# A change to a kernel

A Trainium2 kernel in raw Bass. Each change is traced through the code before it is run; then its result is given, and at the end why.

## The inputs

From the reference program:

~~~python
D_MODEL = 2048
BATCH = 1
SEQ = 512
DEPTH = 1
DEC_BATCH = 8
DEC_SEQ = 4
PAST_LEN = 1024
PAGE_SIZE = 128
N_HEADS = 8
N_KV_HEADS = 2
GQA = N_HEADS // N_KV_HEADS
HEAD_DIM = 128
ATTN_W = N_HEADS * HEAD_DIM
KV_W = N_KV_HEADS * HEAD_DIM
GATE_COLS = 3 * N_HEADS
BLOCK_CMP = 32
STRIDE_CMP = 16
CMP_HID = 256
SEL_BLOCK = 64
TOP_N = 16
WINDOW = 512
Q_BLOCK = 128
CONV_CH = D_MODEL - ATTN_W
CONV_W = 31
IN_COLS = ATTN_W + 6 * KV_W + GATE_COLS + 2 * CONV_CH
D_FF = 5632
FFN_CONV_W = 3
N_MEM = 256
MEM_HEADS = 4
MEM_HEAD_DIM = 128
MEM_W = MEM_HEADS * MEM_HEAD_DIM
ATTN_SCALE = HEAD_DIM ** -0.5
MEM_SCALE = MEM_HEAD_DIM ** -0.5
EPS = 1e-6
kernel_name = 'hymba_nsa_conformer_step'
~~~

The reference program's inputs, by name, type and shape:

~~~text
x_prompt: float32 [1, 512, 2048]
x_sample: float32 [8, 4, 2048]
cache_k_cmp: float32 [1, 80, 128, 2, 128]
cache_v_cmp: float32 [1, 80, 128, 2, 128]
cache_k_sel: float32 [1, 80, 128, 2, 128]
cache_v_sel: float32 [1, 80, 128, 2, 128]
cache_k_win: float32 [1, 8, 512, 2, 128]
cache_v_win: float32 [1, 8, 512, 2, 128]
state_conv: float32 [1, 8, 30, 1024]
state_ffn_conv: float32 [1, 8, 2, 5632]
cache_mem_k: float32 [1, 8, 256, 4, 128]
cache_mem_v: float32 [1, 8, 256, 4, 128]
page_table: int32 [8, 8]
mem_prompt: float32 [1, 256, 2048]
norm_mix_g: float32 [1, 2048]
w_in: float32 [1, 2048, 4632]
b_gate: float32 [1, 24]
cmp_k_pe: float32 [1, 32, 128]
cmp_k_w1: float32 [1, 4096, 256]
cmp_k_b1: float32 [1, 256]
cmp_k_w2: float32 [1, 256, 128]
cmp_v_pe: float32 [1, 32, 128]
cmp_v_w1: float32 [1, 4096, 256]
cmp_v_b1: float32 [1, 256]
cmp_v_w2: float32 [1, 256, 128]
conv_w: float32 [1, 31, 1024]
conv_b: float32 [1, 1024]
conv_ln_g: float32 [1, 1024]
conv_ln_b: float32 [1, 1024]
grp_norm_attn_g: float32 [1, 1024]
grp_norm_conv_g: float32 [1, 1024]
w_out: float32 [1, 2048, 2048]
norm_mem_g: float32 [1, 2048]
mem_norm_g: float32 [1, 2048]
w_mq: float32 [1, 2048, 512]
w_mk: float32 [1, 2048, 512]
w_mv: float32 [1, 2048, 512]
w_mo: float32 [1, 512, 2048]
norm_ffn_g: float32 [1, 2048]
w_ffn_gate: float32 [1, 2048, 5632]
w_ffn_up: float32 [1, 2048, 5632]
ffn_conv_w: float32 [1, 3, 5632]
ffn_conv_b: float32 [1, 5632]
w_ffn_down: float32 [1, 5632, 2048]
norm_final_g: float32 [2048]
~~~

## The kernel

This version passes the check below. Parts that the changes do not touch are left out, as marked.

~~~python
from contextlib import ExitStack
import numpy as np
import concourse.bass as bass
from concourse import mybir
F32 = mybir.dt.float32
I32 = mybir.dt.int32
ALU = mybir.AluOpType
ACT = mybir.ActivationFunctionType
AX_X = mybir.AxisListType.X
ds = bass.ds
P = 128
D = 2048
KT = D // P
SEQ = 512
NB, NT = 8, 4
SAMP = NB * NT
TOK = SEQ + SAMP
HALF = TOK // 2
QB = SEQ // P
HEADS, KV, GQA, DH = 8, 2, 4, 128
ATT = HEADS * DH
KVW = KV * DH
# ... lines 23 to 30 left out
NMEM, MH = 256, 4
MEMW = MH * DH
PAST, PAGE = 1024, 128
PAGES = PAST // PAGE
BLK, STR, HID = 32, 16, 256
HT = HID // P
CHUNKS = PAST // STR
NC_S = CHUNKS - 1
NC_P = SEQ // STR - 1
# ... lines 40 to 42 left out
SCALE = DH ** -0.5
# ... lines 44 to 46 left out
SEG = 4 * KV
# ... lines 48 to 53 left out
def constants():
# ... lines 55 to 71 left out
    at, cols = {}, 0
    for n, a in parts.items():
        at[n] = (cols, cols + a.shape[1])
# ... lines 75 to 80 left out
    def __init__(self, eng, sem, base=0):
        self.eng, self.sem, self.n = eng, sem, base
# ... lines 83 to 87 left out
    def step(self, ins):
        self.tick(ins)
        self.wait()
def hybrid_step(nc, A, O):
    _, CONST_AT, _ = constants()
    NCONST = max(b for _, b in CONST_AT.values())
    with ExitStack() as ctx:
        def sb(name, shape, dt=F32):
            return ctx.enter_context(nc.sbuf_tensor(name, shape, dt))
        def sem(name):
            return ctx.enter_context(nc.semaphore(name))
        XR = sb("xT_region_b", [P, 2 * KT * TOK + 32])
        XT = XR[:, 0:KT * TOK].rearrange("p (a b) -> p a b", a=KT)
        RB = XR[:, KT * TOK + 32:]
        SPILL = nc.dram_tensor("residual_spill", (P, KT * TOK), F32, kind="Internal").ap()
        RC = sb("region_c", [P, N_QKV * TOK])
        RF = sb("region_f", [P, KT * TOK])
# ... lines 105 to 122 left out
        PS = ctx.enter_context(nc.psum_tensor("ps", [P, 8, 512], F32))
# ... lines 124 to 132 left out
        def flat(t, off, *shape, rows=P):
            n = int(np.prod(shape))
            v = t[0:rows, off:off + n]
            names = "abcd"[:len(shape)]
            if len(shape) == 1:
                return v
            return v.rearrange(f"p ({' '.join(names)}) -> p {' '.join(names)}", **dict(zip(names, shape)))
# ... lines 140 to 161 left out
        PAIRS = SEG * CHUNKS // 2
# ... lines 163 to 191 left out
        s_used = [sem(f"slab_used{j}") for j in range(4)]
        s_ps = [sem(f"psum_pair_read{j}") for j in range(4)]
        s_tr = sem("transposed")
        s_te = [sem("turned_by_act"), sem("turned_by_dve")]
# ... lines 196 to 218 left out
        jobs, total = {}, 0
# ... lines 220 to 226 left out
        def end_of(name):
            names = list(jobs)
            k = names.index(name)
            return jobs[names[k + 1]] if k + 1 < len(names) else total
        def turned(eng, upto):
            for p in range(2):
                if (upto + 1 - p) // 2:
                    eng.wait_ge(s_te[p], (upto + 1 - p) // 2)
        SGR = {"glu": 0, "qkv": 4, "w1k": 9, "w1v": 10, "mk": 11, "mv": 12, "mq": 13, "mo": 14, "ffn": 15}
        PGR = {"glu": 0, "qkv": 4, "out": 9, "mq": 9, "mo": 10, "ffn": 14}
# ... lines 237 to 257 left out
        for step in range(8):
# ... lines 259 to 276 left out
        def bank(k):
            return PS[:, 6 + k % 2, :]
# ... lines 279 to 312 left out
        def page_job(step, kv):
            b, pg4 = divmod(step % 8, 2)
            at = (b * KV + kv) * (CHUNKS // 2) + pg4 * 16
            return [(KX[step // 8 % 2][:, :, :, at:at + 16], bank(PAGE_AT[step] + kv).rearrange("p (m e l) -> p l e m", e=2, l=STR))]
        def w2_job(p_, n):
            kind, half = divmod(p_, 2)
# ... lines 319 to 371 left out
        PCT = flat(RB, 7808, KV, P)
        IMP = flat(RB, 8064, KV, N_SEL)
        PEN = flat(RB, 8100, KV, 16)
        SEQL = flat(RB, 8140, KV, 2, 14)
        SOUT = flat(RB, 4352, 2, KVW)
# ... lines 377 to 394 left out
        MR = [flat(RB, 2048 * s, D) for s in range(2)]
        MSCR = flat(RB, 4096, D)
        MT = flat(RC, 0, KT, NMEM)
        KMT = flat(RC, 4096, 2, MEMW)
        VMT = flat(RC, 5120, 2, MEMW)
        KMD = flat(RC, 6144, MH, NMEM)
        QM = flat(RC, 7168, MH, TOK)
        PMB = [flat(RF, 1024 * s, MH, NMEM) for s in range(2)]
        PMT = [flat(RF, 2048 + 512 * s, 2, 2, P) for s in range(2)]
# ... lines 404 to 410 stand in the diff
        s_mst = sem("memory_rows_stored")
        s_msum = sem("memory_sums")
        s_mn = sem("memory_normed")
# ... lines 414 to 419 stand in the diff
        s_mpv = sem("memory_values")
        s_mov = sem("memory_out")
        s_qmp = sem("memory_q_placed")
        s_mop = sem("memory_out_product")
        s_mrt = sem("memory_root")
        s_smx = sem("sample_neg_max")
        s_kmr = [sem(f"memory_key_rows{k}") for k in range(2)]
        s_vmr = [sem(f"memory_value_rows{k}") for k in range(2)]
        AT = flat(RC, 0, 8, TOK)
# ... lines 429 to 434 left out
        HTS = [flat(RF, 2176 * s, 8, HALF) for s in range(3)]
        WS = [flat(RF, 6528, 1024), flat(RF, 7552, 1024), flat(VTF, 0, 1024)]
        OTS = [flat(RC, 4352 + 2176 * s, 8, HALF) for s in range(3)]
        OWS = [flat(RB, 6144, 1024), flat(RB, 7168, 1024), flat(VTF, 0, 1024)]
        EXF = EX[:, :, :].rearrange("p a b -> p (a b)")
        X1, U2, U3, U4 = EXF[:, 40:312], EXF[:, 312:584], EXF[:, 860:1132], EXF[:, 1132:1404]
        MX, NM, SUM, FAC = stat(3, 12), stat(3, 12), stat(3, 12), stat(3, 12)
        SMC, SMS, SMW = stat(KV), stat(KV, 3), stat(KV, 2)
        SNM, SSM, SFC = stat(6), stat(6), stat(6)
        SMN, SJM = stat(KV), stat(KV)
        MSQ, MRT, MRI = stat(2), stat(2), stat(2)
        MMX, MNM, MSU, MFC = stat(2, MH), stat(2, MH), stat(2, MH), stat(2, MH)
        FWT = [EX[:, s, 0:20] for s in range(2)]
        FR = flat(RF, 0, FF, rows=20)
        FSR = flat(RF, 0, FF, rows=18)
# ... lines 450 to 462 left out
        YR = [flat(RB, 2048 * s, D) for s in range(4)] + [flat(RC, 7616, D)]
        SQF = [flat(RF, FF, TOK), VTF[:, 1904:1904 + TOK]]
# ... lines 465 to 474 left out
        s_ya = sem("rows_scaled_by_act")
        s_yd = sem("rows_scaled_by_dve")
        s_yst = sem("rows_stored")
        def mem_job(k):
            if k < end_of("memr"):
                tt, m = divmod(k - jobs["memr"], 4)
                return [(MT[:, 4 * m:4 * m + 4, tt * P:(tt + 1) * P], bank(k).rearrange("p (a t) -> p a t", a=4))]
# ... lines 482 to 493 stand in the diff
                kv, gated = divmod(k - jobs["s_cmp"], 2)
                dst = PTS[0:NC_S, kv, 14, :] if gated else PCT[0:NC_S, kv, :]
                return [(dst, bank(k)[0:NC_S, 0:P])]
            if k < end_of("s_win"):
                b, kv = divmod(k - jobs["s_win"], 2)
                return [(KTS[0].rearrange("p (s k t) -> p s k t", s=2, k=2)[:, b % 2, kv, :], bank(k))]
            if k < end_of("s_sel"):
                r, h = divmod(k - jobs["s_sel"], 2)
                kv = r % 2
                return [(KTS[0].rearrange("p (k h t) -> p k h t", k=2, h=2)[:, kv, h, :], bank(k))]
            if k >= jobs["s_o"]:
                quarter, kv = divmod(k - jobs["s_o"], 2)
# ... lines 506 to 508 left out
            kv, m = divmod(k - jobs["s_p"], 4)
            dst = PTS[:, kv, 4 * m:4 * m + 4, :] if m < 2 else None
            src = bank(k).rearrange("p (a r) -> p a r", a=4)
            if m == 3:
                return [(PTS[0:SAMP, kv, 8, :], src[0:SAMP, 0]), (PTS[0:SAMP, kv, 13, :], src[0:SAMP, 1])]
# ... lines 514 to 522 left out
        def y_job(k):
            m, tt = divmod(k - jobs["y"], 5)
            n = P if tt < 4 else SAMP
# ... lines 526 to 547 left out
        def _(sp):
# ... lines 549 to 557 left out
            def glu_slabs(i, first=0, end=4):
                for j in range(first, end):
                    if type(i) is not int:
                        sp.wait_ge(s_used[j], i + SGR["glu"])
# ... lines 562 to 568 left out
            for k, kind in enumerate("kv"):
                sp.dma_start(CMPR[34 * k:34 * k + BLK, :], A[f"cmp_{kind}_pe"][0]).then_inc(s_rows, 16)
                sp.dma_start(CMPR[34 * k + BLK:34 * k + 34, :],
                             A[f"cmp_{kind}_b1"].rearrange("o (f p) -> (o f) p", p=P)).then_inc(s_rows, 16)
                sp.dma_start(W2[:, k, :, :], A[f"cmp_{kind}_w2"][0].rearrange("(f p) d -> p f d", p=P)).then_inc(s_w2, 16)
# ... lines 574 to 584 left out
            with sp.Fori(0, 5) as i:
                for j in range(4):
                    sp.wait_ge(s_used[j], i + SGR["qkv"])
# ... lines 588 to 593 left out
            def w1_slab(kind, j):
                sp.wait_ge(s_used[j], SGR["w1k"] + kind)
                w1 = A[f"cmp_{'kv'[kind]}_w1"][0].rearrange("(l p) f -> p l f", p=P)
                sp.dma_start(RING[:, j, :].rearrange("p (l f) -> p l f", l=8), w1[:, 8 * j:8 * j + 8, :]).then_inc(s_slab[j], 16)
            for step in range(32):
                p_, r = divmod(step, 8)
                b, pg4 = divmod(r, 2)
                kind, half = divmod(p_, 2)
                if step >= 2:
                    sp.wait_ge(s_tr, PAGE_AT[step - 2] + 2)
                for k in range(4):
                    at = (half * 4 + b) * PAGES + pg4 * 4 + k
                    page = sp.value_load(PTB[0:1, at:at + 1], min_val=0, max_val=79)
                    sp.dma_start(PGS[step % 2][:, k, :],
                                 A[f"cache_{'kv'[kind]}_cmp"][0][ds(page, 1)].rearrange("o t k d -> (o t) (k d)")).then_inc(s_pg[step % 2], 16)
# ... lines 609 to 640 left out
            turned(sp, end_of("s_o"))
# ... lines 642 to 656 left out
            for k, n in enumerate(("w_mk", "w_mv")):
                for j in range(4):
                    sp.wait_ge(s_used[j], SGR["mk"] + k)
                    sp.dma_start(RING[:, j, :].rearrange("p (t n) -> p t n", t=4),
                                 w_tiles(A[n][0])[:, 4 * j:4 * j + 4, :]).then_inc(s_slab[j], 16)
            for j in range(4):
                sp.wait_ge(s_used[j], SGR["mq"])
                sp.dma_start(RING[:, j, :].rearrange("p (t n) -> p t n", t=KT),
                             w_tiles(A["w_mq"][0])[:, :, j * P:(j + 1) * P]).then_inc(s_slab[j], 16)
            for j in range(4):
# ... lines 667 to 679 stand in the diff
            sp.wait_ge(s_mov, QB + 1)
            sp.dma_start(FR[0:16, :], A["state_ffn_conv"][0].rearrange("b t c -> (b t) c")).then_inc(s_fr, 16)
            sp.dma_start(FR[16:19, :], A["ffn_conv_w"][0]).then_inc(s_fr, 16)
            sp.dma_start(FR[19:20, :], A["ffn_conv_b"]).then_inc(s_fr, 16)
            w_gu = [w_tiles(A[n_][0]).rearrange("p (j m) n -> p j m n", j=2) for n_ in ("w_ffn_gate", "w_ffn_up")]
            w_dn = A["w_ffn_down"][0]
            for f0, n, gu, gd in ffn_plan:
                def load_gate_up(i, f0=f0, gu=gu):
                    for k in range(2):
                        for j in range(2):
                            if type(i) is int:
                                if k == 0 and j == 0:
                                    for r in range(4):
                                        sp.wait_ge(s_used[r], SGR["ffn"])
# ... lines 694 to 705 left out
            for tt in range(5):
                n = P if tt < 4 else SAMP
# ... lines 708 to 712 left out
        def _(pe):
            def tr_bank(k):
                if k >= 2:
                    pe.wait_ge(s_te[k % 2], k // 2)
            def turn(dst, src):
                n = src.shape[0]
                return pe.transpose(dst, src, IDENT[0:n, 0:n])
# ... lines 720 to 724 left out
            def groups(n, sg, pg, kts, width, rhs):
                def group(i):
                    for j in range(4):
                        pe.wait_ge(s_slab[j], i * 16 + 16 * (sg + 1))
                        if type(i) is not int:
                            pe.wait_ge(s_ps[j], i + pg)
                        w = RING[:, j, 0:kts * P].rearrange("p (t n) -> p t n", t=kts)
                        tile(j, kts, lambda kt: w[:, kt, :], rhs).then_inc(s_used[j], 1)
# ... lines 733 to 814 left out
            def rows_turned():
# ... lines 816 to 831 left out
                turn(bank(k)[:, 0:68], CMPR).then_inc(s_tr, 1)
            def gate_products():
                pe.wait_ge(s_wg, 48)
                pe.wait_ge(s_ps[1], 1)
# ... lines 836 to 840 left out
            def first_group():
                for j in range(4):
# ... lines 843 to 858 left out
                    mm.then_inc(s_used[j], 1)
# ... lines 860 to 867 left out
            def glu_group(i):
                for j in range(4):
                    pe.wait_ge(s_slab[j], i * 16 + 16)
                    pe.wait_ge(s_ps[j], i)
# ... lines 872 to 874 left out
                    tile(j, KT, lambda kt: w[:, kt, :], hrhs(HTL)).then_inc(s_used[j], 1)
# ... lines 876 to 930 left out
            for g in range(5):
                for j in range(4):
                    pe.wait_ge(s_slab[j], 16 * (SGR["qkv"] + g + 1))
                    pe.wait_ge(s_ps[j], PGR["qkv"] + g)
# ... lines 935 to 937 left out
                    tile(j, KT, lambda kt: w[:, kt, :], hrhs(HTL)).then_inc(s_used[j], 1)
                    if j == 0:
                        pe.wait_ge(s_ps[3], PGR["qkv"] + g)
                        beside_qkv(g)
            pe.wait_ge(s_ps[3], PGR["out"])
# ... lines 943 to 951 left out
            def second_layer(p_):
                kind, half = divmod(p_, 2)
# ... lines 954 to 974 left out
            for j in range(3):
                pe.wait_ge(s_ps[j], PGR["out"])
# ... lines 977 to 980 left out
            for p_ in range(4):
                kind, half = divmod(p_, 2)
                later = NEXT if half else NEXTW
                for l in range(STR):
                    g = p_ * STR + l
                    for j in (l // 8, 2 + l // 8):
                        pe.wait_ge(s_slab[j], 16 * (SGR["w1k"] + kind + 1))
                    pe.wait_ge(s_fir, g + 1)
                    first, last = l == 0, l == STR - 1
                    for f in range(HT):
                        c = slice(f * P, (f + 1) * P)
                        for r in ((0, 1, 2), (2, 1, 0))[f]:
# ... lines 993 to 997 left out
                            if f and r and half and l % 8 == 7:
                                mm.then_inc(s_used[l // 8 + 2 * (r - 1)], 1)
# ... lines 1000 to 1005 left out
            def scores(u):
# ... lines 1007 to 1010 left out
                at = 2 * SEG * NC_S + kv * NC_P
# ... lines 1012 to 1051 left out
            for kv in range(KV):
                for b in range(NB):
                    at = (b * KV + kv) * NC_S
# ... lines 1055 to 1057 left out
            for kv in range(KV):
                pe.wait_ge(s_ss_, 1)
                for gated in range(2):
                    k = jobs["s_cmp"] + 2 * kv + gated
                    tr_bank(k)
                    turn(bank(k)[0:NC_S, 0:P], PSC[:, kv, gated, :]).then_inc(s_tr, 1)
# ... lines 1064 to 1069 left out
            def rows_turned(quarter):
                pe.wait_ge(s_sor, quarter + 1)
                for kv in range(KV):
                    k = jobs["s_o"] + 2 * quarter + kv
                    tr_bank(k)
                    turn(bank(k)[:, 0:P], SOUT[:, quarter, kv * DH:(kv + 1) * DH]).then_inc(s_tr, 1)
# ... lines 1076 to 1092 left out
            for b in range(NB):
                pe.wait_ge(s_sraw[b % 2], 16 * 4 + 128 * (b // 2 + 1))
                for kv in range(KV):
                    for h in range(2):
                        k = jobs["s_sel"] + 4 * b + 2 * kv + h
                        tr_bank(k)
                        for a in range(4):
                            at = (4 * h + a) * KVW + kv * DH
# ... lines 1101 to 1156 left out
            for kind in range(2):
                for j in range(4):
                    pe.wait_ge(s_slab[j], 16 * (SGR["mk"] + kind + 1))
                    w = RING[:, j, :].rearrange("p (t n) -> p t n", t=4)
                    for a in range(4):
                        for tt in range(2):
                            kt = 4 * j + a
                            mm = pe.matmul(PS[:, 2 * kind + tt, :], MT[:, kt, tt * P:(tt + 1) * P], w[:, a, :],
                                           start=(kt == 0), stop=(kt == KT - 1))
                    mm.then_inc(s_used[j], 1)
                if kind == 0:
# ... lines 1168 to 1171 left out
            for tt in range(2):
                k = jobs["memk"] + tt
                tr_bank(k)
                pe.wait_ge(s_mke, 1)
                for a in range(4):
                    ins = turn(bank(k)[:, a * P:(a + 1) * P], KMT[:, tt, a * P:(a + 1) * P])
                ins.then_inc(s_tr, 1)
            pe.wait_ge(s_h, HBASE["ffn"])
            turned(pe, end_of("memk"))
            pe.wait_ge(s_mke, 2)
            groups(1, SGR["mq"], PGR["mq"], KT, P, hrhs(HTL))
            for j in range(4):
                pe.wait_ge(s_ps[j], PGR["mo"])
            def mem_scores(u):
                if u >= 2:
                    pe.wait_ge(s_mex, u - 1)
                for h in range(MH):
                    mm = pe.matmul(PS[:, 2 * (u % 2) + h // 2, (h % 2) * NMEM:(h % 2 + 1) * NMEM], QM[:, h, u * P:(u + 1) * P],
                                   KMD[:, h, :], start=True, stop=True)
# ... lines 1191 to 1236 stand in the diff
            for st in range(2):
                ins = turn(bank(k)[:, st * P:(st + 1) * P], PMS[:, st * P:(st + 1) * P])
            ins.then_inc(s_tr, 1)
            turned(pe, end_of("msp"))
            for b in range(NB):
                pe.wait_ge(s_vmr[b % 2], 16 * (b // 2 + 1))
                for h in range(MH):
                    at = h * SAMP + b * NT
                    for st in range(2):
                        mm = pe.matmul(PS[:, 2, at:at + NT], VMR[b % 2][:, st, h * DH:(h + 1) * DH], PMST[:, st, at:at + NT],
                                       start=(st == 0), stop=(st == 1))
                mm.then_inc(s_mpv, 1)
            pe.wait_ge(s_mov, QB + 1)
            for m in range(4):
                pe.wait_ge(s_slab[m], 16 * (SGR["mo"] + 1))
                w = RING[:, m, :].rearrange("p (t n) -> p t n", t=4)
                for j in range(4):
                    pe.wait_ge(s_ps[j], PGR["mo"] + m)
                    tile(j, MH, lambda kt: w[:, kt, j * P:(j + 1) * P], hrhs(QM)).then_inc(s_used[m] if j == 3 else s_mop, 1)
            pe.wait_ge(s_ps[0], PGR["ffn"])
# ... lines 1257 to 1263 left out
            pe.wait_ge(s_ps[3], PGR["ffn"])
            for m in range(2):
                k = jobs["ffp"] + m
                tr_bank(k)
# ... lines 1268 to 1271 left out
            for j in range(1, 3):
                pe.wait_ge(s_ps[j], PGR["ffn"])
            h_ready = [(s_h, HBASE["ffn"] + 8), (s_h, HBASE["ffn"] + 16), (s_tsum, 2), (s_tsum, 3), (s_tsum, 1), (s_tsum, 4)]
            for f0, n, gu, gd in ffn_plan:
# ... lines 1276 to 1279 left out
                at, last = AT[:, 0:n, :].rearrange("p (m j) t -> p j m t", j=2), 7 * ((f0 + n) // 2 - 1)
# ... lines 1281 to 1319 left out
        def _(act):
            def turned_tile(k, job):
                if k % 2 == 0:
                    act.wait_ge(s_tr, k + 1)
                    for dst, src in job(k):
                        ins = act.activation(dst, src, ACT.Copy)
                    ins.then_inc(s_te[0], 1)
# ... lines 1327 to 1329 left out
            def first_product(i, q, k):
# ... lines 1331 to 1333 left out
                act.activation(X1, prod(k, 0), ACT.Copy).then_inc(s_part, 1)
            def squares(name, src, ready, pair=0):
# ... lines 1336 to 1344 left out
                act.activation(halves(SG[:, :]), PAIR[pair], ACT.Sqrt, bias=cst("eps"), scale=1.0 / (n * P)).then_inc(s_rt, 1)
# ... lines 1346 to 1353 left out
            def late_root(which, pair):
                act.wait_ge(s_nss, which + 1)
                act.activation(halves(SG[:, :]), PAIR[pair], ACT.Sqrt, bias=cst("eps"), scale=1.0 / D).then_inc(s_rt, 1)
# ... lines 1357 to 1360 left out
            for kt in range(0, KT, 2):
                act.activation(HTL[:, kt, :], XT[:, kt, :], ACT.Copy, scale=VEC[:, kt, 0:1]).then_inc(s_gain[0], 1)
# ... lines 1363 to 1371 left out
            act.activation(halves(SG[:, :]), PAIR[2], ACT.Sqrt, bias=cst("eps"), scale=1.0 / D).then_inc(s_rt, 1)
            act.wait_ge(s_g0, 1)
            act.activation(SG[:, :], SG[:, :], ACT.Sigmoid).then_inc(s_sg, 1)
            act.wait_ge(s_used[3], 1)
# ... lines 1376 to 1379 left out
            act.activation(halves(GT), PS[0:GATES, 2:4, 0:HALF], ACT.Sigmoid, bias=BG[:, :]).then_inc(s_gs, 1)
            def glu_gate(i):
                for t in range(2):
                    act.wait_ge(s_used[2 * t + 1], i + 1)
# ... lines 1384 to 1393 left out
            for g in range(5):
                for j in range(4):
                    act.wait_ge(s_used[j], SGR["qkv"] + 1 + g)
                    if g == 4 and j == 0:
                        act.wait_ge(s_ust, 16 * (1 + NB))
                    act.activation(halves(C[:, 4 * g + j, :]), PAIR[j], ACT.Copy).then_inc(s_ps[j], 1)
# ... lines 1400 to 1411 left out
                    if g == 2 and j == 2:
                        for kt in range(CT):
                            act.wait_ge(s_yl, kt + 1)
                            act.activation(MIX[:, CT + kt, :], MIX[:, CT + kt, :], ACT.Silu, bias=CONVP[:, kt, 33:34]).then_inc(s_y, 1)
# ... lines 1416 to 1429 left out
            for p_ in range(4):
                kind, half = divmod(p_, 2)
# ... lines 1432 to 1438 left out
                for f in range(HT):
                    act.activation(HOD[f][:, 0:width], PS[:, 3 * f, 0:width], ACT.Copy).then_inc(s_my, 1)
                if p_:
                    act.wait_ge(s_tr, W2_AT[p_ - 1] + W2N[p_ - 1])
                for f in range(HT):
                    act.wait_ge(s_yy, 4 * p_ + 2 * f + 2)
                    if half == 0:
                        act.wait_ge(s_cb, 2 * kind + f + 1)
# ... lines 1447 to 1456 left out
            for u in range(10):
                if u >= 2:
# ... lines 1459 to 1465 left out
                    act.activation(C[:, kv * GQA:(kv + 1) * GQA, qb * P:(qb + 1) * P],
                                   PS[:, 5, :].rearrange("p (g q) -> p g q", g=GQA), ACT.Copy).then_inc(s_ov, 1)
                if u < 8:
                    n = (UNITS[u][1] + 1) * P
                    act.wait_ge(s_nm, u + 1)
                    for h in range(GQA):
                        for br, (a, m) in enumerate(((0, n), (512, n), (1024, NC_P))):
                            v, c = PBUF[u % 3][:, h, a:a + m], 3 * h + br
                            act.activation(v, v, ACT.Exp, bias=NM[:, u % 3, c:c + 1], scale=SCALE,
                                           accum_out=SUM[:, u % 3, c:c + 1]).then_inc(s_ex, 1)
            act.wait_ge(s_smx, 1)
            for kv in range(KV):
                act.activation(PSC[:, kv, 0, :], PSC[:, kv, 0, :], ACT.Exp, bias=SNM[:, kv:kv + 1], scale=SCALE,
                               accum_out=SSM[:, kv:kv + 1]).then_inc(s_se, 1)
# ... lines 1480 to 1490 left out
            for kv in range(KV):
                act.activation(PSS[:, kv, :], PSS[:, kv, :], ACT.Exp, bias=SNM[:, 2 + kv:3 + kv], scale=SCALE,
                               accum_out=SSM[:, 2 + kv:3 + kv]).then_inc(s_se, 1)
                act.activation(PSW[:, kv, :], PSW[:, kv, :], ACT.Exp, bias=SNM[:, 4 + kv:5 + kv], scale=SCALE,
                               accum_out=SSM[:, 4 + kv:5 + kv]).then_inc(s_se, 1)
# ... lines 1496 to 1508 left out
            for k in range(jobs["s_o"] + 2, end_of("s_o")):
                turned_tile(k, s_job)
            turned(act, end_of("s_o"))
# ... lines 1512 to 1517 left out
            for tt in range(2):
                if tt:
                    act.wait_ge(s_msum, tt)
                act.activation(MSCR, MR[tt], ACT.Square, accum_out=MSQ[:, tt:tt + 1]).then_inc(s_msum, 1)
            act.wait_ge(s_msum, 2)
            act.activation(MRT, MSQ, ACT.Sqrt, bias=cst("eps"), scale=1.0 / D).then_inc(s_mrt, 1)
# ... lines 1524 to 1526 left out
            for k in range(jobs["memr"], end_of("memr")):
                if k % 2 == 0:
                    act.wait_ge(s_tr, k + 1)
                    dst, src = mem_job(k)[0]
                    m = (k - jobs["memr"]) % 4
                    for a in range(4):
                        ins = act.activation(dst[:, a, :], src[:, a, :], ACT.Copy, scale=VEC[:, 4 * m + a, 2:3])
                    ins.then_inc(s_te[0], 1)
            late_squares(0, lambda kt: act.wait_ge(s_fl, 4 * (kt // 2 + 1)))
            for kind, dst in ((0, KMT), (1, VMT)):
                act.wait_ge(s_used[3], SGR["mk"] + kind + 1)
                act.activation(dst, PS[:, 2 * kind:2 * kind + 2, :], ACT.Copy).then_inc(s_mke, 1)
                if kind == 0:
                    late_root(0, 2)
            turned_tiles("memk", mem_job)
# ... lines 1542 to 1571 stand in the diff
            late_squares(1, lambda kt: act.wait_ge(s_ps[kt % 4], PGR["mo"] + kt // 4 + 1))
            late_root(1, 0)
            turned_tiles("ffp", ffp_job)
            for f0, n, gu, gd in ffn_plan:
                def gate_up(i, f0=f0, gu=gu):
                    first_product(i, gu, 0)
                    first_product(i, gu + 1, 1)
                    act.wait_ge(s_quad, i * (2 * PRODUCTS) + PRODUCTS * (gu + 1))
                    for t in range(2):
                        f = i * 2 + (f0 + t)
                        act.activation(GSV[:, ds(f, 1), 0:2].rearrange("p o t -> p (o t)"), GX[t][:, SEQ:SEQ + 2], ACT.Copy)
                        act.activation(GSV[:, ds(f, 1), 2:18].rearrange("p o (b t) -> p (o b) t", b=NB),
                                       GX[t][:, 2 + SEQ:].rearrange("p (b t) -> p b t", b=NB)[:, :, 4:6], ACT.Copy)
# ... lines 1585 to 1600 left out
                for i in range(4):
                    first_product(0, gd + 2 * i, 0)
                    for t in range(4 * i - 4, 4 * i) if i else ():
                        final_square(t)
                        act.wait_ge(s_fsq, t + 1)
                        act.activation(XT[:, t, :], XT[:, t, :], ACT.Copy, scale=VEC[:, t, 4:5]).then_inc(s_fg, 1)
# ... lines 1607 to 1613 left out
            act.activation(FRT[0:SAMP, 4:5], PS[0:SAMP, 5, 4:5], ACT.Sqrt, bias=cst("eps", SAMP), scale=1.0 / D).then_inc(s_frt, 1)
            act.activation(FRT[:, 0:4], PS[:, 5, 0:4], ACT.Sqrt, bias=cst("eps"), scale=1.0 / D).then_inc(s_frt, 1)
            act.wait_ge(s_frs, 2)
            turned(act, end_of("y"))
            for tt in range(5):
                n = P if tt < 4 else SAMP
                act.activation(YR[tt][0:n, 0:1024], YR[tt][0:n, 0:1024], ACT.Copy, scale=FRS[0:n, tt:tt + 1]).then_inc(s_ya, 1)
        @block.vector
        def _(dve):
            own = Chain(dve, s_dv)
            def turned_tile(k, job):
                if k % 2 == 1:
                    dve.wait_ge(s_tr, k + 1)
                    for dst, src in job(k):
                        ins = dve.tensor_copy(dst, src)
                    ins.then_inc(s_te[1], 1)
# ... lines 1630 to 1633 left out
            def inverse_root():
                roots[0] += 1
                dve.wait_ge(s_rt, roots[0])
                dve.reciprocal(RS[:, :], SG[:, :]).then_inc(s_rs, 1)
# ... lines 1638 to 1714 left out
            for kt in range(KT):
                if kt < KT - 1:
                    dve.wait_ge(s_raw, kt + 1)
                else:
                    dve.wait_ge(s_used[1], 1)
# ... lines 1720 to 1722 left out
            def conv_tiles(i):
                loop = Chain(dve, s_cvl, i * STEPS)
                for t in range(2):
# ... lines 1726 to 1729 left out
                    dve.wait_ge(s_used[2 * t], i + 1)
                    first, second = PAIR[2 * t][:, 0, :], PAIR[2 * t][:, 1, :]
                    if type(i) is int and t == 0:
                        dve.wait_ge(s_used[1], 1)
# ... lines 1734 to 1740 left out
                    dve.tensor_copy(UC[:, ds(ct, 1), 0:PREV].rearrange("p o t -> p (o t)"), E[:, SEQ:SEQ + PREV]).then_inc(s_ps[2 * t], 1)
                    dve.tensor_copy(UC[:, ds(ct, 1), PREV:].rearrange("p o (b t) -> p (o b) t", b=NB), S[:, :, PREV:]).then_inc(s_ps[2 * t + 1], 1)
# ... lines 1743 to 1792 left out
            def prompt_rows(kind):
                for kv in range(KV):
                    at = PAIRS + kv * 16
# ... lines 1796 to 1800 left out
            def operands(p_, l):
                kind, half = divmod(p_, 2)
# ... lines 1803 to 1806 left out
                for j in (l // 8, 2 + l // 8):
                    dve.wait_ge(s_slab[j], 16 * (SGR["w1k"] + kind + 1))
# ... lines 1809 to 1818 left out
            def outputs_summed(p_):
                kind, half = divmod(p_, 2)
# ... lines 1821 to 1832 left out
                if half == 0:
# ... lines 1834 to 1837 left out
                    for f in range(HT):
                        at = 34 * kind + BLK + f
                        dve.tensor_tensor(BIAS[:, f:f + 1], HEV[f][:, WIDE - 1:WIDE], CMPP[:, at:at + 1], ALU.add).then_inc(s_cb, 1)
# ... lines 1841 to 1864 left out
            def largest(u):
# ... lines 1866 to 1890 left out
                dve.tensor_scalar(NM[:, u % 3, :], MX[:, u % 3, :], FLOOR, -SCALE, ALU.max, ALU.mult).then_inc(s_nm, 1)
# ... lines 1892 to 1943 left out
            dve.tensor_scalar(SNM[:, 0:2], SMC, -SCALE, None, ALU.mult).then_inc(s_smx, 1)
# ... lines 1945 to 1994 left out
            dve.tensor_scalar(SNM[:, 2:6], SNM[:, 2:6], -SCALE, None, ALU.mult).then_inc(s_smx, 1)
# ... lines 1996 to 2032 left out
            own.step(dve.reciprocal(MRI, MRT))
# ... lines 2034 to 2038 left out
            for k in range(jobs["memr"], end_of("memr")):
                if k % 2 == 1:
                    dve.wait_ge(s_tr, k + 1)
                    dst, src = mem_job(k)[0]
                    m = (k - jobs["memr"]) % 4
                    dve.tensor_tensor(dst, src, VEC[:, 4 * m:4 * m + 4, 2:3].broadcast_to([P, 4, P]), ALU.mult).then_inc(s_te[1], 1)
            def add_square(which, kt):
                if kt > 1:
                    dve.wait_ge(s_nac, which * (KT - 1) + kt - 1)
                dve.wait_ge(s_nsq, which * KT + kt + 1)
                dve.tensor_tensor(SG[:, :], SG[:, :], SQ[kt % 2], ALU.add).then_inc(s_nac, 1)
            for kt in range(1, KT):
                add_square(0, kt)
            inverse_root()
            turned(dve, end_of("memr"))
# ... lines 2054 to 2084 stand in the diff
            dve.tensor_scalar(PMS, PMS, MFC[:, 0, 0:1], None, ALU.mult).then_inc(s_mpn, 1)
            turned_tiles("msp", mem_job)
            for m in range(4):
                for j in range(4):
                    if j < 3:
                        dve.wait_ge(s_mop, 3 * m + j + 1)
                    else:
                        dve.wait_ge(s_used[m], SGR["mo"] + 1)
                    dve.tensor_tensor(halves(XT[:, 4 * m + j, :]), PAIR[j], halves(XT[:, 4 * m + j, :]), ALU.add).then_inc(s_ps[j], 1)
# ... lines 2094 to 2099 left out
            turned(dve, end_of("ffp"))
# ... lines 2101 to 2209 left out
            dve.reciprocal(FRS[:, 0:4], FRT[:, 0:4]).then_inc(s_frs, 1)
            dve.reciprocal(FRS[0:SAMP, 4:5], FRT[0:SAMP, 4:5]).then_inc(s_frs, 1)
# ... lines 2212 to 2289 left out
~~~

## The check

Each version is built for the chip and then run in the instruction-level simulator with its race detector on. The run must end, and the outputs must be finite and agree with the reference within bounds. A version can fail by a data race, a semaphore race, a deadlock, NaN or inf, wrong values, a read of memory that it has not written, or a refusal by the build. The simulator fills memory that was never written with NaN and refuses most reads of bytes that still belong to an earlier tile. The race detector takes semaphore waits and drains, with what follows from them, as order. Queue order serves between TensorE's matmuls and transposes, except in the row-tile case below; on another engine it does not order a compute instruction's write after an earlier compute instruction's read, whatever the distance. It also counts as data races, when nothing orders them, two engines on one PSUM bank and 32-partition quadrant, reads included; two matmuls from different row tiles of one tiling mode into one bank and quadrant; and two Pool instructions in which different Q7 cores both read or both write the same 16 partitions, the cores being counted from each operand's start partition. A wait on an engine's compute instruction covers its earlier compute instructions. Most reads of SBUF or PSUM bytes last written under another tensor's name are refused, padding included.

## Change 1, to the kernel above

~~~diff
--- before.py
+++ after.py
@@ -404,7 +404,7 @@
         QMP = flat(RF, 3072, MH, NB, SAMP)
         PMS = flat(RF, 4096, NMEM)
         PMST = flat(RF, 4352, 2, P)
-        KMR = [flat(RB, 1024 * s, 2, MEMW) for s in range(2)]
+        KMR = [flat(RF, 4864 + 1024 * s, 2, MEMW) for s in range(2)]
         KMS = [flat(RB, 2048 + 1024 * s, MH, NMEM) for s in range(2)]
         VMR = [flat(RB, 4096 + 1024 * s, 2, MEMW) for s in range(2)]
         s_mr = sem("memory_rows")
@@ -414,6 +414,12 @@
         s_mkv = sem("memory_kv_product")
         s_mke = sem("memory_kv_read")
         s_msc = sem("memory_scores")
+        s_mks = sem("memory_sample_scores")
+        MEM_ORDER = [("s", 0), ("s", 1), ("p", 0), ("s", 2), ("s", 3), ("p", 1), ("s", 4), ("s", 5), ("p", 2), ("s", 6), ("p", 3), ("s", 7)]
+        def mp_at(u):
+            return jobs["mp"] + 2 * MEM_ORDER.index(("p", u))
+        def ms_at(b):
+            return jobs["mp"] + 2 * MEM_ORDER.index(("s", b))
         s_mnm = sem("memory_neg_max")
         s_mex = sem("memory_exps")
         s_mpn = sem("memory_probs")
@@ -482,12 +488,12 @@
             if k < end_of("memk"):
                 tt = k - jobs["memk"]
                 return [(KMD[:, :, tt * P:(tt + 1) * P], bank(k).rearrange("p (a t) -> p a t", a=4))]
-            if k < end_of("mp"):
-                s = k - jobs["mp"]
-                return [(PMT[s % 2].rearrange("p a b c -> p (a b c)"), bank(k))]
             if k < end_of("ms"):
-                b, tt = divmod(k - jobs["ms"], 2)
-                return [(KMS[b % 2][:, :, tt * P:(tt + 1) * P], bank(k).rearrange("p (a t) -> p a t", a=4))]
+                at, tt = divmod(k - jobs["mp"], 2)
+                kind, n = MEM_ORDER[at]
+                if kind == "p":
+                    return [(PMT[tt].rearrange("p a b c -> p (a b c)"), bank(k))]
+                return [(KMS[n % 2][:, :, tt * P:(tt + 1) * P], bank(k).rearrange("p (a t) -> p a t", a=4))]
             return [(PMST.rearrange("p a b -> p (a b)"), bank(k)[:, 0:256])]
         def s_job(k):
             if k < end_of("s_cmp"):
@@ -667,13 +673,14 @@
                 sp.wait_ge(s_used[j], SGR["mo"])
                 sp.dma_start(RING[:, j, :].rearrange("p (t n) -> p t n", t=4),
                              w_tiles(A["w_mo"][0])[:, :, j * 512:(j + 1) * 512]).then_inc(s_slab[j], 16)
-            for j in range(4):
-                sp.wait_ge(s_used[j], SGR["mo"])
             for b in range(NB):
                 if b >= 2:
-                    sp.wait_ge(s_tr, jobs["ms"] + 2 * (b - 1))
+                    sp.wait_ge(s_tr, ms_at(b - 2) + 2)
                 sp.dma_start(KMR[b % 2], A["cache_mem_k"][0, b].rearrange("(t p) h d -> p t (h d)", p=P)).then_inc(s_kmr[b % 2], 16)
             for b in range(NB):
+                if b == 0:
+                    for j in range(4):
+                        sp.wait_ge(s_used[j], SGR["mo"])
                 if b >= 2:
                     sp.wait_ge(s_mpv, QB + b - 1)
                 sp.dma_start(VMR[b % 2], A["cache_mem_v"][0, b].rearrange("(t p) h d -> p t (h d)", p=P)).then_inc(s_vmr[b % 2], 16)
@@ -1191,46 +1198,64 @@
                 mm.then_inc(s_msc, 1)
             def mem_values(u):
                 pe.wait_ge(s_mpn, u + 1)
-                if u >= 2:
-                    pe.wait_ge(s_mov, u - 1)
                 for m in range(2):
-                    k = jobs["mp"] + 2 * u + m
+                    k = mp_at(u) + m
                     tr_bank(k)
                     for a in range(2):
                         for st in range(2):
                             ins = turn(bank(k)[:, (2 * a + st) * P:(2 * a + st + 1) * P], PMB[u % 2][:, 2 * m + a, st * P:(st + 1) * P])
                     ins.then_inc(s_tr, 1)
+            def mem_products(u):
+                if u:
+                    pe.wait_ge(s_mov, u)
                 for m in range(2):
-                    k = jobs["mp"] + 2 * u + m
+                    k = mp_at(u) + m
                     pe.wait_ge(s_te[k % 2], k // 2 + 1)
                     for a in range(2):
                         h = 2 * m + a
                         for st in range(2):
-                            mm = pe.matmul(PS[:, 4 + u % 2, h * P:(h + 1) * P], VMT[:, st, h * DH:(h + 1) * DH], PMT[m][:, a, st, :],
+                            mm = pe.matmul(PS[:, 4, h * P:(h + 1) * P], VMT[:, st, h * DH:(h + 1) * DH], PMT[m][:, a, st, :],
                                            start=(st == 0), stop=(st == 1))
                 mm.then_inc(s_mpv, 1)
+            def sample_keys(b):
+                pe.wait_ge(s_kmr[b % 2], 16 * (b // 2 + 1))
+                for tt in range(2):
+                    k = ms_at(b) + tt
+                    tr_bank(k)
+                    for a in range(4):
+                        ins = turn(bank(k)[:, a * P:(a + 1) * P], KMR[b % 2][:, tt, a * P:(a + 1) * P])
+                    ins.then_inc(s_tr, 1)
+            def sample_scores(b):
+                if b == 0:
+                    pe.wait_ge(s_qmp, 1)
+                turned(pe, ms_at(b) + 2)
+                for h in range(MH):
+                    mm = pe.matmul(PS[h * SAMP:(h + 1) * SAMP, 5, 0:NMEM], QMP[:, h, b, :], KMS[b % 2][:, h, :],
+                                   start=(b == 0), stop=(b == NB - 1))
+                mm.then_inc(s_mks, 1)
+            mem_scores(0)
+            sample_keys(0)
+            mem_scores(1)
+            sample_keys(1)
+            sample_scores(0)
             for u in range(QB):
-                mem_scores(u)
-                if u:
-                    mem_values(u - 1)
-            mem_values(QB - 1)
-            pe.wait_ge(s_qmp, 1)
-            pe.wait_ge(s_mex, QB)
-            for b in range(NB + 1):
-                if b < NB:
-                    pe.wait_ge(s_kmr[b % 2], 16 * (b // 2 + 1))
-                    for tt in range(2):
-                        k = jobs["ms"] + 2 * b + tt
-                        tr_bank(k)
-                        for a in range(4):
-                            ins = turn(bank(k)[:, a * P:(a + 1) * P], KMR[b % 2][:, tt, a * P:(a + 1) * P])
-                        ins.then_inc(s_tr, 1)
-                if b:
-                    turned(pe, jobs["ms"] + 2 * b)
-                    for h in range(MH):
-                        mm = pe.matmul(PS[h * SAMP:(h + 1) * SAMP, 0, 0:NMEM], QMP[:, h, b - 1, :], KMS[(b - 1) % 2][:, h, :],
-                                       start=(b == 1), stop=(b == NB))
-                    mm.then_inc(s_msc, 1)
+                mem_values(u)
+                if u < QB - 1:
+                    sample_keys(2 * u + 2)
+                    sample_scores(2 * u + 1)
+                else:
+                    sample_keys(NB - 1)
+                    sample_scores(NB - 2)
+                mem_products(u)
+                if u + 2 < QB:
+                    mem_scores(u + 2)
+                if u < QB - 2:
+                    sample_keys(2 * u + 3)
+                    sample_scores(2 * u + 2)
+                elif u == QB - 2:
+                    sample_keys(5)
+                    sample_scores(4)
+            sample_scores(NB - 1)
             pe.wait_ge(s_mpn, QB + 1)
             k = jobs["msp"]
             tr_bank(k)
@@ -1542,30 +1567,42 @@
             for j in range(4):
                 act.wait_ge(s_used[j], SGR["mq"] + 1)
                 act.activation(halves(QM[:, j, :]), PAIR[j], ACT.Copy).then_inc(s_ps[j], 1)
-            for u in range(QB + 1):
-                if u < QB:
-                    act.wait_ge(s_mnm, u + 1)
-                    if u >= 2:
-                        act.wait_ge(s_tr, jobs["mp"] + 2 * (u - 1))
-                    for h in range(MH):
-                        ins = act.activation(PMB[u % 2][:, h, :], PS[:, 2 * (u % 2) + h // 2, (h % 2) * NMEM:(h % 2 + 1) * NMEM],
-                                             ACT.Exp, bias=MNM[:, u % 2, h:h + 1], scale=SCALE, accum_out=MSU[:, u % 2, h:h + 1])
-                    ins.then_inc(s_mex, 1)
+            def mem_exps(u):
+                act.wait_ge(s_mnm, u + 1)
+                if u >= 2:
+                    act.wait_ge(s_tr, mp_at(u - 2) + 2)
+                for h in range(MH):
+                    ins = act.activation(PMB[u % 2][:, h, :], PS[:, 2 * (u % 2) + h // 2, (h % 2) * NMEM:(h % 2 + 1) * NMEM],
+                                         ACT.Exp, bias=MNM[:, u % 2, h:h + 1], scale=SCALE, accum_out=MSU[:, u % 2, h:h + 1])
+                ins.then_inc(s_mex, 1)
+            def mem_turned(u):
                 if u:
-                    if u >= 2:
-                        act.wait_ge(s_mpv, u - 1)
-                    for k in range(jobs["mp"] + 2 * (u - 1), jobs["mp"] + 2 * u):
-                        turned_tile(k, mem_job)
                     act.wait_ge(s_mpv, u)
-                    act.activation(QM[:, :, (u - 1) * P:u * P], PS[:, 4 + (u - 1) % 2, :].rearrange("p (h q) -> p h q", h=MH),
-                                   ACT.Copy).then_inc(s_mov, 1)
-            for b in range(NB):
+                for k in (mp_at(u), mp_at(u) + 1):
+                    turned_tile(k, mem_job)
+            def mem_out(u):
+                act.wait_ge(s_mpv, u + 1)
+                act.activation(QM[:, :, u * P:(u + 1) * P], PS[:, 4, :].rearrange("p (h q) -> p h q", h=MH),
+                               ACT.Copy).then_inc(s_mov, 1)
+            def keys_turned(b):
                 if b >= 2:
-                    act.wait_ge(s_msc, QB + b - 1)
-                for k in (jobs["ms"] + 2 * b, jobs["ms"] + 2 * b + 1):
+                    act.wait_ge(s_mks, b - 1)
+                for k in (ms_at(b), ms_at(b) + 1):
                     turned_tile(k, mem_job)
+            keys_turned(0)
+            mem_exps(0)
+            keys_turned(1)
+            mem_exps(1)
+            for u in range(QB):
+                mem_turned(u)
+                keys_turned(2 * u + 2 if u < QB - 1 else NB - 1)
+                mem_out(u)
+                if u < QB - 1:
+                    keys_turned(2 * u + 3)
+                if u + 2 < QB:
+                    mem_exps(u + 2)
             act.wait_ge(s_mnm, QB + 1)
-            act.activation(PMS, PS[:, 0, 0:NMEM], ACT.Exp, bias=MNM[:, 0, 0:1], scale=SCALE, accum_out=MSU[:, 0, 0:1]).then_inc(s_mex, 1)
+            act.activation(PMS, PS[:, 5, 0:NMEM], ACT.Exp, bias=MNM[:, 0, 0:1], scale=SCALE, accum_out=MSU[:, 0, 0:1]).then_inc(s_mex, 1)
             turned_tiles("msp", mem_job)
             act.wait_ge(s_mpv, QB + NB)
             act.activation(QM[:, :, SEQ:TOK], PS[:, 2, 0:P].rearrange("p (h r) -> p h r", h=MH), ACT.Copy).then_inc(s_mov, 1)
@@ -2054,31 +2091,46 @@
             dve.wait_ge(s_tr, end_of("memr"))
             normed(KT, lambda kt: HTL[:, kt, :], lambda kt: XT[:, kt, :], lambda kt: VEC[:, kt, 1:2])
             turned_tiles("memk", mem_job)
-            for u in range(QB + 1):
-                if u < QB:
-                    dve.wait_ge(s_msc, u + 1)
-                    sc = PS[:, 2 * (u % 2):2 * (u % 2) + 2, :].rearrange("p b (a n) -> p b a n", a=2)
-                    own.step(dve.tensor_reduce(MMX[:, u % 2, :].rearrange("p (b a) -> p b a", b=2), sc, AX_X, ALU.max))
-                    dve.tensor_scalar(MNM[:, u % 2, :], MMX[:, u % 2, :], -SCALE, None, ALU.mult).then_inc(s_mnm, 1)
-                if u:
-                    if u >= 2:
-                        dve.wait_ge(s_mpv, u - 1)
-                    for k in range(jobs["mp"] + 2 * (u - 1), jobs["mp"] + 2 * u):
-                        turned_tile(k, mem_job)
-                if u < QB:
-                    dve.wait_ge(s_mex, u + 1)
-                    own.step(dve.reciprocal(MFC[:, u % 2, :], MSU[:, u % 2, :]))
-                    dve.tensor_tensor(PMB[u % 2], PMB[u % 2], MFC[:, u % 2, :].unsqueeze(2).broadcast_to([P, MH, NMEM]), ALU.mult).then_inc(s_mpn, 1)
             own.step(dve.memset(QMP, 0.0))
+            for j in range(4):
+                dve.wait_ge(s_ps[j], PGR["mo"])
             diag = bass.AP(RF, 3072, [[KT * TOK, P], [NB * SAMP, MH], [SAMP + NT, NB], [1, NT]])
             dve.tensor_copy(diag, QM[:, :, SEQ:TOK].rearrange("p h (b t) -> p h b t", b=NB)).then_inc(s_qmp, 1)
-            for b in range(NB):
+            def mem_largest(u):
+                dve.wait_ge(s_msc, u + 1)
+                sc = PS[:, 2 * (u % 2):2 * (u % 2) + 2, :].rearrange("p b (a n) -> p b a n", a=2)
+                own.step(dve.tensor_reduce(MMX[:, u % 2, :].rearrange("p (b a) -> p b a", b=2), sc, AX_X, ALU.max))
+                dve.tensor_scalar(MNM[:, u % 2, :], MMX[:, u % 2, :], -SCALE, None, ALU.mult).then_inc(s_mnm, 1)
+            def mem_scaled(u):
+                dve.wait_ge(s_mex, u + 1)
+                own.step(dve.reciprocal(MFC[:, u % 2, :], MSU[:, u % 2, :]))
+                dve.tensor_tensor(PMB[u % 2], PMB[u % 2], MFC[:, u % 2, :].unsqueeze(2).broadcast_to([P, MH, NMEM]), ALU.mult).then_inc(s_mpn, 1)
+            def mem_turned(u):
+                if u:
+                    dve.wait_ge(s_mpv, u)
+                for k in (mp_at(u), mp_at(u) + 1):
+                    turned_tile(k, mem_job)
+            def keys_turned(b):
                 if b >= 2:
-                    dve.wait_ge(s_msc, QB + b - 1)
-                for k in (jobs["ms"] + 2 * b, jobs["ms"] + 2 * b + 1):
+                    dve.wait_ge(s_mks, b - 1)
+                for k in (ms_at(b), ms_at(b) + 1):
                     turned_tile(k, mem_job)
-            dve.wait_ge(s_msc, QB + NB)
-            own.step(dve.tensor_reduce(MMX[:, 0, 0:1], PS[:, 0, 0:NMEM], AX_X, ALU.max))
+            mem_largest(0)
+            keys_turned(0)
+            mem_largest(1)
+            mem_scaled(0)
+            keys_turned(1)
+            for u in range(QB):
+                mem_turned(u)
+                if u + 1 < QB:
+                    mem_scaled(u + 1)
+                keys_turned(2 * u + 2 if u < QB - 1 else NB - 1)
+                if u + 2 < QB:
+                    mem_largest(u + 2)
+                if u < QB - 1:
+                    keys_turned(2 * u + 3)
+            dve.wait_ge(s_mks, NB)
+            own.step(dve.tensor_reduce(MMX[:, 0, 0:1], PS[:, 5, 0:NMEM], AX_X, ALU.max))
             dve.tensor_scalar(MNM[:, 0, 0:1], MMX[:, 0, 0:1], -SCALE, None, ALU.mult).then_inc(s_mnm, 1)
             dve.wait_ge(s_mex, QB + 1)
             own.step(dve.reciprocal(MFC[:, 0, 0:1], MSU[:, 0, 0:1]))
~~~

### Trace

1. The diff in order.
 - `KMR` moves from `RB` to `RF` 4864..6911.
 - New semaphore `s_mks`, list `MEM_ORDER` and helpers `mp_at` and `ms_at` renumber the transposes.
 - `mem_job` decodes 12 pairs of jobs from `jobs["mp"]`.
 - SP: the `s_used` wait moves from the `KMR` loads to the `VMR` loads; the `KMR` reuse wait becomes `ms_at(b - 2) + 2`.
 - PE: prompt values go to bank 4 only and sample scores to bank 5; transposes, scores and products are interleaved by new helpers.
 - ACT and DVE: matching interleaves; the `QMP` memset and diagonal copy move earlier; sample reads move from bank 0 to bank 5.

2. Space in `RF`. `QMP` holds 3072..4095, `PMS` 4096..4351, `PMST` 4352..4607. `KMR` takes 4864..5887 and 5888..6911, inside the 16 * 544 = 8704 columns. `FR` overlaps `KMR` later, but its DMA waits `s_mov` at `QB + 1`. That follows `s_mpv` at `QB + NB`, after every key transpose on PE. No overlap fault here.

3. Does `KMR` lose its guard? The `w_mo` loop just before it already does `sp.wait_ge(s_used[j], SGR["mo"])` for every j, so the mq products are finished. The moved wait costs nothing for `KMR`.

4. The early `own.step(dve.memset(QMP, 0.0))` precedes the `s_ps` waits. Whether `HTL` lies in `RF` is on a line left out, so nothing is concluded. The diagonal copy from `QM` follows waits on all four `s_ps` at `PGR["mo"]`, so its source is complete.

5. Job numbering. Let B = `jobs["mp"]`. The order s0 s1 p0 s2 s3 p1 s4 s5 p2 s6 p3 s7 gives s0 at B, p0 at B+4, s2 at B+6, s3 at B+8, p1 at B+10, s4 at B+12, s5 at B+14, p2 at B+16, s6 at B+18, p3 at B+20, s7 at B+22. That is 24 jobs, equal to the earlier 8 + 16. PE must issue them in exactly this order, since `s_tr` counts transposes.

6. PE by hand, `QB` = 4. Before the loop: keys 0, keys 1, scores 0.
 - u=0: p0, keys 2, scores 1, product 0, prompt scores 2, then `u < QB - 2`: keys 3, scores 2.
 - u=1: p1, keys 4, scores 3, product 1, prompt scores 3, then `u < QB - 2` (1 < 2): keys 5, scores 4.
 - u=2: p2, keys 6, scores 5, product 2; then `u < QB - 2` is false and `elif u == QB - 2` is true: `sample_keys(5)` and `sample_scores(4)`.
 - u=3: p3, keys 7, scores 6, product 3; then scores 7.
 Keys 5 and scores 4 are issued twice. Does anything skip the first issue? At u=1, 2*1+3 = 5 and 2*1+2 = 4, so both are real.

7. What guards the second `sample_keys(5)`? Its k is B+14 and B+15. `tr_bank(k)` waits only `s_te[k % 2]` at `k // 2`, a count already passed before p2. The wait on `s_kmr[1]` is 16 * (5 // 2 + 1) = 48, also passed. So these transposes write banks 6 and 7 straight after product 2.

8. Who uses those banks then? Job s6 (B+18, B+19) was transposed into the same two banks at the start of u=2. ACT and DVE read them in `keys_turned(6)`. Between keys 6 and the duplicate, PE waits for turned jobs through s5 (`sample_scores(5)`), for `s_mov` at 2, and for p2 at `s_te` `k // 2 + 1`. None covers the s6 copies. ACT issues `keys_turned(6)` after `mem_turned(2)` and before `mem_out(2)`, so of the `s_mov` counts only the later 3 would cover that copy; PE does not wait for 3 before the duplicate. DVE even does `mem_scaled(3)` first. The duplicate PE writes and the s6 reads share bank and quadrants unordered. The Trainium skill's PSUM page says a TensorE write against another engine's read on one bank and quadrant is a collision, not arbitrated.

9. Further conflicts from the duplicate. `sample_scores(4)` reads `KMS[0]`, which `keys_turned(6)` is writing; its `turned(pe, ms_at(4) + 2)` passed long before. SP loads `KMR[1]` for b=7 once `s_tr` reaches `ms_at(5) + 2` = B+16, reached at the first keys 5. The second keys 5 reads `KMR[1]` with nothing ordering it against that DMA. The b=4 scores are also added a second time in bank 5.

10. ACT and DVE by hand: sample turns are 0, 1, then 2, 3 at u=0, 4, 5 at u=1, 6, 7 at u=2, and 7 again at u=3. Does the early `keys_turned(7)` hang? It wants `s_mks` 6, met by scores 0..5, and `s_tr` at B+23 and B+24. `s_tr` stands at B+20 after keys 6 and B+22 after the duplicate. p3 needs `s_mpn` 4; DVE issued `mem_scaled(3)` before `keys_turned(6)`, and ACT issued exps 3 at u=1. So p3 goes out and brings `s_tr` to B+24. The early turn proceeds with p3's data into `KMS[1]`. It does not stall; it consumes the wrong job.

11. Does the tail hang? The extra `s_te` counts only make PE waits easier. Keys 7 and scores 7 then issue, and `s_mks` ends at 9, above the wanted 8. ACT and DVE find `s_tr` above their targets. No cycle appears, so a hang does not pre-empt the races.

12. Other parts. Bank 4 reuse: `mem_products` waits `s_mov` at u, so the preceding ACT copy is done. Bank 5: start at b=0 in four separate quadrants and accumulation across other banks' work is legitimate, since `first_mm` clears only its own bank and quadrants. The final read waits `s_mks` at 8, which nine increments can meet one matmul group early, so DVE's bank 5 reduction can also overlap scores 7.

13. Weighing. The duplicate key transposes at u=2 collide with the s6 copies on banks 6 and 7, and no wait on any path orders them. That comes before the doubled b=4 scores or the p3 data in `KMS[1]` can reach an output. The forecast is a data race, with wrong values behind it and a hang the less likely alternative.

Verdict before the run: it fails with a data race (chance of passing: 3 in 100).

### Result

The version failed with a data race.

~~~text
RaceCondition: Single-core race (core 0)
READ(region_f) without proper synchronization with prior op WRITE(region_f) that updates memory_key_rows1 to 64, but this READ only waited on memory_key_rows1 >= 48. The prior op is SDMA packets on HWDGE queue of SP (qSPDynamicHW) engines 0,1,2,3,4,5,6,7,8,9,10,11,12,13,14,15 (#360 on engine 0).
Prior Instruction I-3534 :  SP DMACopy wait:S[transposed]>=258 out=[dt.float32@region_f_set+5888:[[8704, 128], [512, 2], [1, 512]]] in=[dt.float32@in_cache_mem_k_set+917504:[[512, 128], [65536, 2], [1, 512]]] queue=qSPDynamicHW mode=Copy oob_is_err=True cce_op=AluOpType.bypass single_packet=False ant_dge_precooked=True  update:S[memory_key_rows1]+=16
Current Instruction I-8433 :  PE Matmult wait:S[turned_by_act]>=128 out=[dt.float32@ps_set+3072:[[4096, 128], [1, 128]]] in=[dt.float32@consts_set:[[1084, 128], [1, 128]], dt.float32@region_f_set+5888:[[8704, 128], [1, 128]]] start_tensor_calc=True stop_tensor_calc=True is_transpose=True tile_size=(128, 128) tile_position=(0, 0) 
~~~

## Trying a fix

Step 9 found it: count 64 of `memory_key_rows1` is the load of key 7, 48 that of key 5, and `transposed` 258 is `ms_at(5) + 2`. The reader is the duplicate `sample_keys(5)`, job 256. Step 10's early `keys_turned(7)` on ACT and DVE needs mending too.

~~~diff
--- before.py
+++ after.py
@@ -1253,7 +1253,4 @@
                     sample_keys(2 * u + 3)
                     sample_scores(2 * u + 2)
-                elif u == QB - 2:
-                    sample_keys(5)
-                    sample_scores(4)
             sample_scores(NB - 1)
             pe.wait_ge(s_mpn, QB + 1)
@@ -1598,5 +1595,5 @@
                 keys_turned(2 * u + 2 if u < QB - 1 else NB - 1)
                 mem_out(u)
-                if u < QB - 1:
+                if u < QB - 2:
                     keys_turned(2 * u + 3)
                 if u + 2 < QB:
@@ -2128,5 +2125,5 @@
                 if u + 2 < QB:
                     mem_largest(u + 2)
-                if u < QB - 1:
+                if u < QB - 2:
                     keys_turned(2 * u + 3)
             dve.wait_ge(s_mks, NB)
~~~

Each key and score is now issued once, so 24 transposes follow `MEM_ORDER` and `s_mks` ends at 8. ACT and DVE turn key 6, then prompt unit 3, then key 7. Key 7 needs `s_mks` 6, which `sample_scores(5)` supplies, so no cycle appears. The remaining risk is a hidden overlap: where `HTL` lies is left out, and the `QMP` memset precedes the `s_ps` waits. Chance of passing: 88 in 100.

The patched version passed the check.

The pass confirms that the three hunks together leave a schedule the check accepts; the patched version was not run on a chip. The patch cures the fault: it deletes the repeated calls, adds no wait, and gives up none of the interleaving that the change set out to add. No run tested a hunk alone, so the need for the ACT and DVE hunks rests on the code.

## Why change 1 failed

The deciding rule is behind the message: waits or drains, with what follows from them, must order an engine's read and a DMA's write of the same bytes one after the other. The repeated read's wait for 48 does not cover key 7's load, which brings 64, and that load's wait for 258 is met by the first keys 5, so it does not cover the repeated read. Before the change, `for b in range(NB + 1)` transposed each key block once, so `s_tr` released a slot to SP only after its last read.

With the PE hunk alone, ACT and DVE would wait in the early `keys_turned(7)` before copying p3, while PE's keys 7 need those copies: likely a deadlock, not run.

A chip would meet the fault too. The Trainium skill's DMA page makes the completion semaphore the order, and by the code the extra `sample_scores(4)` accumulates a second term into bank 5 anyway.

The trace in hindsight. The forecast of a data race was right. Step 6 decided it by finding keys 5 and scores 4 issued twice, and step 9 named the reported pair. Step 13 ranked the collision on banks 6 and 7 first, while the simulator reported the DMA pair; the code supports that collision too, but no run shows it. The patched version lacks the bank collision, the `KMS[0]` overlap, the ninth `s_mks` increment and the early `keys_turned(7)`. Step 4 left the unprinted place of `HTL` open; the patched version keeps that early memset, and the simulator does not object.

To carry over. When a loop is unrolled into an interleaved schedule with special cases at the end, list every call index for each trip on each engine, and check that each buffer job is issued and consumed once. A repeated reader passes its old semaphore counts although the slot may already be refilling.
